# A change to a kernel

A Trainium2 kernel in Tile for eight cores. Each change is traced through the code before it is run; then its result is given, and at the end why.

## The inputs

From the reference program:

~~~python
D_MODEL = 2048
BATCH = 1
SEQ = 256
DEPTH = 1
GRID_W = 64
CTX_LEN = 256
NA_HEADS = 8
NA_HEAD_DIM = 128
NA_WIDTH = NA_HEADS * NA_HEAD_DIM
NA_KH_MAX = 8
NA_KW = 16
FT_GROUPS = 4
FT_GROUP_DIM = 128
FT_WIDTH = FT_GROUPS * FT_GROUP_DIM
POOL_WINDOWS = (2, 4, 8, 16)
POOL_GROUP_DIM = 128
POOL_WIDTH = len(POOL_WINDOWS) * POOL_GROUP_DIM
SC_WIDTH = 512
SC_CONV = 3
N_BRANCH = 4
IN_WIDTH = 3 * NA_WIDTH + FT_WIDTH + POOL_WIDTH + 3 * SC_WIDTH
D_FF = 256 * math.ceil(8 * D_MODEL / (3 * 256))
N_MOD = 6
RMS_EPS = 1e-6
kernel_name = 'hybrid_natten_fnet_pool_shortconv_dit'
_drawn_inputs = setup_float32
def setup_float32(seed: int = 0) -> dict:
    key = jax.random.key(0)
    ks = jax.random.split(key, 32)
    f32 = jnp.float32
    L = DEPTH
    D = D_MODEL
    def nrm(k, shape, scale):
        return jax.random.normal(k, shape, f32) * scale
    return {
        'x': nrm(ks[0], (BATCH, SEQ, D), 1.0),
        'c': nrm(ks[1], (BATCH, D), 1.0),
        'ctx': nrm(ks[2], (BATCH, CTX_LEN, D), 1.0),
        'c_ctx': nrm(ks[3], (D,), 1.0),
        'w_mod': nrm(ks[4], (L, D, N_MOD * D), D ** -0.5),
        'b_mod': nrm(ks[5], (L, N_MOD * D), 0.01),
        'norm1_w': 1.0 + nrm(ks[6], (L, D), 0.05),
        'w_in': nrm(ks[7], (L, D, IN_WIDTH), D ** -0.5),
        'q_norm_w': 1.0 + nrm(ks[8], (L, NA_HEAD_DIM), 0.05),
        'k_norm_w': 1.0 + nrm(ks[9], (L, NA_HEAD_DIM), 0.05),
        'rpb': nrm(ks[10], (L, NA_HEADS, 2 * NA_KH_MAX - 1, 2 * NA_KW - 1), 0.5),
        'w_pool': nrm(ks[11], (L, len(POOL_WINDOWS), POOL_GROUP_DIM, POOL_GROUP_DIM), POOL_GROUP_DIM ** -0.5),
        'pool_scale': 1.0 + nrm(ks[12], (L, POOL_WIDTH), 0.05),
        'conv_w': nrm(ks[13], (L, SC_CONV, SC_WIDTH), SC_CONV ** -0.5),
        'w_gate': nrm(ks[14], (L, N_BRANCH, D, D), D ** -0.5),
        'w_pa': nrm(ks[15], (L, NA_WIDTH, D), NA_WIDTH ** -0.5),
        'w_pb': nrm(ks[16], (L, FT_WIDTH, D), FT_WIDTH ** -0.5),
        'w_pc': nrm(ks[17], (L, POOL_WIDTH, D), POOL_WIDTH ** -0.5),
        'w_pd': nrm(ks[18], (L, SC_WIDTH, D), SC_WIDTH ** -0.5),
        'w_o': nrm(ks[19], (L, D, D), D ** -0.5),
        'norm2_w': 1.0 + nrm(ks[20], (L, D), 0.05),
        'w_ffn_gate': nrm(ks[21], (L, D, D_FF), D ** -0.5),
        'w_ffn_up': nrm(ks[22], (L, D, D_FF), D ** -0.5),
        'w_ffn_down': nrm(ks[23], (L, D_FF, D), D_FF ** -0.5),
    }
def setup_float32(seed=0):
    import zlib
    import numpy as np
    out = dict(_drawn_inputs(seed))
    spreads = {}
    factors = {'ctx': 2.671,
     'b_mod': 2.836,
     'q_norm_w': 8.0,
     'k_norm_w': 8.0,
     'rpb': 5.824,
     'pool_scale': 4.224,
     'norm2_w': 2.701}
    for name, (base, spread) in spreads.items():
        noise = np.random.default_rng([zlib.crc32(name.encode()), seed]).standard_normal(out[name].shape)
        drawn = base * np.exp(spread * noise) if base else spread * noise
        out[name] = jnp.asarray(drawn.astype(out[name].dtype))
    for name, factor in factors.items():
        out[name] = (out[name] * factor).astype(out[name].dtype)
    return out
def setup_inputs():
    return {k: jnp.asarray(v).astype(jnp.bfloat16) for k, v in setup_float32(0).items()}
~~~

## The kernel

This version passes the check below. Lines that stand in the diff are not repeated here, as marked.

~~~python
import math
from contextlib import ExitStack
import ml_dtypes
import numpy as np
import concourse.bass as bass
from concourse import mybir
BF = mybir.dt.bfloat16
F32 = mybir.dt.float32
ALU = mybir.AluOpType
ACT = mybir.ActivationFunctionType
AXL = mybir.AxisListType
ALL = ("core_a", "core_b", "hbm")
G8 = [list(range(8))]
EPS = 1e-6
NEG = -30000.0
LEAD = 2.4
# ... lines 17 to 25 stand in the diff
        "w_pa": (None, None, ALL),
        "w_pb": (None, None, ALL),
        "w_pc": (None, None, ALL),
        "w_pd": (None, None, ALL),
        "w_o": (None, None, ALL),
        "norm2_w": (None, ALL),
        "w_ffn_gate": (None, None, ALL),
        "w_ffn_up": (None, None, ALL),
        "w_ffn_down": (None, None, ALL),
    }
def _tables():
    L, C = 256, 128
    l = np.arange(L)
    c = np.arange(C)
    ang_l = 2 * np.pi * ((l[:, None] * l[None, :]) % L) / L
    ang_c = 2 * np.pi * ((c[:, None] * c[None, :]) % C) / C
    a1 = np.zeros((8, L, L))
    a2 = np.zeros((8, L, L))
    b1 = np.zeros((8, C, C))
    b2 = np.zeros((8, C, C))
    flags = np.zeros((8, 128, 2), np.float32)
    for r in range(4):
        a1[r] = np.cos(ang_l) / 16.0
        a2[r] = np.sin(ang_l) / 16.0
        b1[r] = np.cos(ang_c) / math.sqrt(C)
        b2[r] = -np.sin(ang_c) / math.sqrt(C)
        flags[r, :, 1] = 1.0
    for g, w in enumerate((2, 4, 8, 16)):
        m = np.zeros((L, L))
        for p in range(L):
            lo, hi = max(p - w // 2, 0), min(p - w // 2 + w, L)
            m[p, lo:hi] = 1.0 / (hi - lo)
            m[p, p] -= 1.0
        a1[4 + g] = m.T
        flags[4 + g, :, 0] = 1.0
    j = np.arange(64)
    cs = np.clip(j - 8, 0, 48)
    mask = np.where((j[None, :] >= cs[:, None]) & (j[None, :] < cs[:, None] + 16), 0.0, NEG)
    mask = np.concatenate([mask, mask], 0)
    bf = ml_dtypes.bfloat16
    ta = np.stack([a1, a2], 1).reshape(8, 2, 2, 128, L).transpose(0, 3, 1, 2, 4).reshape(8, 128, 1024)
    tb = np.stack([b1, b2], 1).transpose(0, 2, 1, 3).reshape(8, 128, 256)
    packed = np.concatenate([ta, tb, np.broadcast_to(mask, (8, 128, 64)), flags], 2)
    return dict(t_all=packed.astype(bf), t_id=np.eye(128).astype(bf))
def kernel(tc, ins, outs):
    nc = tc.nc
    v, s, g, te, sy = nc.vector, nc.scalar, nc.gpsimd, nc.tensor, nc.sync
    out = outs[0]
    tab = {k: nc.inline_tensor(a, name=k) for k, a in _tables().items()}
    scratch = nc.dram_tensor("rpb_scratch", [7, 64, 128], BF)
    def kp(ap, p=128):
        return ap.rearrange("(k p) c -> p k c", p=p)
    es = ExitStack()
    P = es.enter_context(tc.sbuf_pool(name="persist", bufs=1))
    PS = es.enter_context(tc.psum_pool(name="ps", bufs=1))
    def acc(name, shape, dt=F32):
        return PS.tile(shape, dt, name=name, tag="acc", bufs=4)
    def wk(name, shape, dt=F32):
# ... lines 84 to 92 stand in the diff
    xg2 = [W[:, 0:2064].rearrange("p (r f) -> p r f", r=8), W[:, 2064:4112].rearrange("p (r f) -> p r f", r=8)]
    brC = P.tile([64, 8, 256], BF, name="brC")
    brC2 = P.tile([128, 4, 256], BF, name="brC2")
    yg = [U[:, i * 2048:(i + 1) * 2048].rearrange("p (r f) -> p r f", r=8) for i in range(2)]
    ssg = P.tile([8, 256], F32, name="ssg")
# ... lines 98 to 104 stand in the diff
    R2 = P.tile([128, 16384], BF, name="R2")
    R3 = P.tile([128, 16384], BF, name="R3")
    win = R1[:, 0:11264].rearrange("p (k c) -> p k c", k=16)
    hcT = R1[:, 11264:15360].rearrange("p (k t) -> p k t", k=16)
    xr = R1[0:64, 15360:17408]
    xn = R1[0:64, 17408:19456]
    xs = R1[:, 19456:19968].rearrange("p (k t) -> p k t", k=16)
    cs_ = R1[:, 19968:20480].rearrange("p (k t) -> p k t", k=16)
    tabs = R1[:, 20480:21826]
    tA = tabs[:, 0:1024].rearrange("p (w t l) -> p w t l", w=2, t=2)
    tB = tabs[:, 1024:1280].rearrange("p (w c) -> p w c", w=2)
    msk = tabs[:, 1280:1344]
    flgb = tabs[:, 1344:1346]
    wgu = R1[:].rearrange("p (k c) -> p k c", k=16)
# ... lines 119 to 126 stand in the diff
    identf = P.tile([128, 128], F32, name="identf")
    early_cm = tc.sbuf_pool(name="early", bufs=1)
    E = early_cm.__enter__()
# ... lines 130 to 136 stand in the diff
    def send(dst, src, repeat=None, rearrange=None):
        sem = cc.sems[nsem[0]]
        nsem[0] += 1
        inc = cc.remote_dma_broadcast_einops(dst, src, remote_sem=sem, repeat=repeat, rearrange=rearrange)
        cc.wait_inc(sem, inc, acquire=[dst])
    stream = []
    SYNC = mybir.DependencyInfo(mybir.DependencyClass.Sync, mybir.DependencyReason.DATA)
    def load(eng, dst, src, cost):
        ins_ = eng.dma_start(out=dst, in_=src)
        behind = 0.0
        for prev, c_ in reversed(stream):
            if behind >= LEAD:
                tc.add_manual_dep(ins_.ins, prev.ins.name, SYNC, reason="stream")
# ... lines 150 to 167 stand in the diff
    nw = E.tile([4, 128], BF, name="nw")
    cwr = E.tile([3, 64], BF, name="cwr")
    g.dma_start(out=nw[0:1, :], in_=ins["q_norm_w"][:, :])
    g.dma_start(out=nw[1:2, :], in_=ins["k_norm_w"][:, :])
    g.dma_start(out=nw[2:4, :], in_=ins["norm2_w"][0].rearrange("(k p) -> k p", p=128))
    g.dma_start(out=cwr[:], in_=ins["conv_w"][0])
    uT = E.tile([64, 258], BF, name="uT")
    g.memset(uT[:], 0.0)
    ones = P.tile([128, 1], BF, name="ones")
# ... lines 177 to 185 stand in the diff
    for k in range(16):
        src = ins["w_in"][0, k * 128:(k + 1) * 128]
        load(sy, win[:, k, 0:512].rearrange("p (j c) -> p j c", j=4),
             src[:, 0:4096].rearrange("p (j c) -> p j c", j=4)[:, :, bass.ds(pid * 128, 128)], 0.73)
        load(sy, win[:, k, 512:704].rearrange("p (j c) -> p j c", j=3),
             src[:, 4096:5632].rearrange("p (j c) -> p j c", j=3)[:, :, bass.ds(pid * 64, 64)], 0.27)
    BR = (1, 2, 0, 3)
    for i in BR:
        for k in range(0, 16, 4):
            load(sy, wg[:, i, k:k + 4], kp(ins["w_gate"][0, i, k * 128:(k + 4) * 128]), 0.79)
        if i == 1:
            sy.dma_start(out=tabs, in_=tab["t_all"][bass.ds(pid, 1)].rearrange("o p c -> p (o c)"))
            sy.dma_start(out=wpl[:], in_=ins["w_pool"][0, bass.ds(pid % 4, 1)].rearrange("o p c -> p (o c)"))
            sy.dma_start(out=psr[:], in_=ins["pool_scale"][:, bass.ds((pid % 4) * 128, 128)])
        if i == 3:
            sy.dma_start(out=xo[:], in_=ins["x"][0, :, bass.ds(pid * 256, 256)].rearrange("(t p) c -> p t c", p=128))
    load(sy, wp[:, 8:12], kp(ins["w_pb"][0]), 0.79)
    load(sy, wp[:, 12:16], kp(ins["w_pc"][0]), 0.79)
# ... lines 204 to 222 stand in the diff
    rs = E.tile([64, 1], F32, name="rs")
    v.scalar_tensor_tensor(rs[:], ssq[:, 0:1], EPS, ssq[:, 1:2], ALU.add, ALU.add)
    g.tensor_tensor(rs[:], rs[:], mh[0:64, 0:1], ALU.pow)
    v.tensor_scalar(xn[:, 0:1024], xr[:, 0:1024], rs[:], None, ALU.mult)
    s.activation(xn[:, 1024:2048], xr[:, 1024:2048], ACT.Identity, scale=rs[:])
    for h in range(2):
        pxt = wk(f"pxt{h}", [128, 8, 64], BF)
        for k in range(8):
            te.transpose(pxt[:, k, :], xn[:, (h * 8 + k) * 128:(h * 8 + k + 1) * 128], ident[0:64, 0:64])
# ... lines 232 to 252 stand in the diff
    bias_t = E.tile([128, 2, 4, 64], BF, name="bias_t")
    g.dma_start(out=scratch[:, :, :], in_=pad[:, None, :].broadcast_to([7, 64, 128]))
    for rr in range(4):
        src = bass.AP(scratch, (3 - rr) * 8192 + 63, [[127, 64], [8192, 4], [1, 64]])
        g.dma_start(out=bias_t[(rr % 2) * 64:(rr % 2) * 64 + 64, rr // 2], in_=src)
    v.tensor_copy(identf[:], ident[:])
    pnw = wk("pnw", [128, 4], BF)
    te.transpose(pnw[:], nw[:], ident[0:4, 0:4])
    pcw = wk("pcw", [64, 4], BF)
    te.transpose(pcw[:, 0:3], cwr[:], ident[0:3, 0:3])
    nwT = P.tile([128, 4], F32, name="nwT")
    v.tensor_copy(nwT[:], pnw[:])
    qks = E.tile([128, 1], F32, name="qks")
# ... lines 266 to 280 stand in the diff
    for k in range(16):
        st, sp = k == 0, k == 15
        for t in range(2):
            te.matmul(psA[t][:], hT[:, k, t * 128:(t + 1) * 128], win[:, k, 0:512], start=st, stop=sp)
            te.matmul(psB[:, t, :], hT[:, k, t * 128:(t + 1) * 128], win[:, k, 512:704], start=st and t == 0, stop=sp,
                      skip_group_check=True)
        for t in range(2):
            te.matmul(psC[:, t, :], hcT[:, k, t * 128:(t + 1) * 128], win[:, k, 128:384], start=st and t == 0, stop=sp,
                      skip_group_check=True)
    th = {}
    def gate_mm(i, ct):
        pg = wk(f"pg{i}{ct}", [128, 256])
        for k in range(16):
            te.matmul(pg[:], wg[:, i, k, ct * 128:(ct + 1) * 128], hT[:, k, :], start=(k == 0), stop=(k == 15))
        return pg
    def gate_act(i, ct, pg):
        if i not in th:
            th[i] = P.tile([128, 2, 256], BF, name=f"th{i}")
        s.activation(th[i][:, ct], pg[:], ACT.Tanh, scale=0.5)
    ss = E.tile([128, 6], F32, name="ss")
    jk = E.tile([128, 128], F32, name="jk")
    fx = E.tile([128, 2, 128], BF, name="fx")
    sv = E.tile([128, 2, 128], BF, name="sv")
    uu = E.tile([128, 2, 64], BF, name="uu")
    vv = E.tile([128, 4, 128], BF, name="vv")
    for t in range(2):
        s.activation(jk[:], psA[t][:, 0:128], ACT.Square, scale=128.0 ** -0.5, accum_out=ss[:, t:t + 1])
        s.activation(jk[:], psA[t][:, 128:256], ACT.Square, scale=128.0 ** -0.5, accum_out=ss[:, 2 + t:3 + t])
    for t in range(2):
        s.activation(jk[:], psC[:, t, 0:128], ACT.Square, scale=128.0 ** -0.5, accum_out=ss[:, 4 + t:5 + t])
    v.tensor_copy(sv[:], psB[:, :, 0:128])
    v.tensor_tensor(uu[:], psB[:, :, 128:192], sv[:, :, 0:64], ALU.mult)
    for t in range(2):
        v.tensor_copy(fx[:, t], psA[t][:, 384:512])
    rq = E.tile([128, 6], F32, name="rq")
    v.tensor_scalar(rq[:], ss[:], EPS, None, ALU.add)
    g.tensor_tensor(rq[:], rq[:], mh[:, 0:6], ALU.pow)
    for t in range(2):
        s.copy(vv[:, t], psA[t][:, 256:384])
    s.copy(vv[:, 2:4], psC[:, :, 128:256])
    qn = E.tile([128, 2, 128], BF, name="qn")
    kn = E.tile([128, 4, 128], BF, name="kn")
    for t in range(2):
        v.tensor_scalar(qn[:, t], psA[t][:, 0:128], rq[:, t:t + 1], None, ALU.mult)
        v.tensor_scalar(kn[:, t], psA[t][:, 128:256], rq[:, 2 + t:3 + t], None, ALU.mult)
        v.tensor_scalar(kn[:, 2 + t], psC[:, t, 0:128], rq[:, 4 + t:5 + t], None, ALU.mult)
    pu = wk("pu", [64, 2, 256], BF)
    for t in range(2):
        te.transpose(pu[:, 0, t * 128:(t + 1) * 128], uu[:, t], ident[:])
        te.transpose(pu[:, 1, t * 128:(t + 1) * 128], sv[:, t, 64:128], ident[:])
    pps = wk("pps", [128, 2], BF)
    te.transpose(pps[:, 0:1], psr[:], ident[0:1, 0:1])
    flg = E.tile([128, 2], F32, name="flg")
    v.tensor_copy(flg[:], flgb)
    v.scalar_tensor_tensor(tB[:, 0, :], wpl[:], flg[:, 0:1], tB[:, 0, :], ALU.mult, ALU.add)
    fscl = E.tile([128, 1], F32, name="fscl")
    v.scalar_tensor_tensor(fscl[:], pps[:, 0:1], flg[:, 0:1], flg[:, 1:2], ALU.mult, ALU.add)
    v.tensor_tensor(bias_t[:].rearrange("p t a c -> p (t a) c"), bias_t[:].rearrange("p t a c -> p (t a) c"),
                    msk[:, None, :].broadcast_to([128, 8, 64]), ALU.add)
    pg10 = gate_mm(1, 0)
    pw = acc("pw", [128, 2, 256])
    for w in range(2):
        for t in range(2):
            te.matmul(pw[:, w], fx[:, t], tA[:, w, t, :], start=(w == 0 and t == 0), stop=(t == 1), skip_group_check=True)
    pws = E.tile([128, 2, 256], BF, name="pws")
    s.copy(pws[:], pw[:])
    gate_act(1, 0, pg10)
    pq = acc("pq", [128, 256], BF)
    for t in range(2):
        te.transpose(pq[:, t * 128:(t + 1) * 128], qn[:, t], ident[:])
    pk = acc("pk", [128, 512], BF)
    for t in range(4):
        te.transpose(pk[:, t * 128:(t + 1) * 128], kn[:, t], ident[:])
    qT = E.tile([128, 256], BF, name="qT")
    kT = E.tile([128, 512], BF, name="kT")
    v.tensor_scalar(qT[:], pq[:], qks[:], None, ALU.mult)
    v.tensor_copy(kT[:], pk[:])
    y0 = E.tile([64, 256], F32, name="y0")
    yc = E.tile([64, 256], BF, name="yc")
    v.tensor_copy(uT[:, 1:257], pu[:, 0, :])
    v.tensor_scalar(y0[:], uT[:, 1:257], cw[:, 1:2], None, ALU.mult)
    v.scalar_tensor_tensor(y0[:], uT[:, 0:256], cw[:, 0:1], y0[:], ALU.mult, ALU.add)
    v.scalar_tensor_tensor(y0[:], uT[:, 2:258], cw[:, 2:3], y0[:], ALU.mult, ALU.add)
    v.tensor_tensor(yc[:], y0[:], pu[:, 1, :], ALU.mult)
    send(brC[:], yc[:], repeat="R p f -> S p R f")
    pf2 = acc("pf2", [128, 256])
    for w in range(2):
        te.matmul(pf2[:], tB[:, w, :], pws[:, w], start=(w == 0), stop=(w == 1))
    fo = E.tile([128, 256], BF, name="fo")
    s.activation(fo[:], pf2[:], ACT.Identity, scale=fscl[:])
    send(brF, fo[:], repeat="R p f -> S p R f")
    pg11 = gate_mm(1, 1)
    Sp = []
    for t in range(2):
        sp_ = acc(f"S{t}", [128, 512])
        te.matmul(sp_[:], qT[:, t * 128:(t + 1) * 128], kT[:], start=True, stop=False, skip_group_check=True)
        te.matmul(sp_[:, 0:256], ident[:], bias_t[:, t].rearrange("p a c -> p (a c)"), start=False, stop=True,
                  skip_group_check=True)
        Sp.append(sp_)
    gate_act(1, 1, pg11)
    pg20 = gate_mm(2, 0)
    pT = E.tile([128, 4, 256], BF, name="pT")
    nm = E.tile([128, 2], F32, name="nm")
    es_ = E.tile([128, 2], F32, name="es_")
    ri = E.tile([128, 2], F32, name="ri")
    pf = [E.tile([128, 512], F32, name=f"pf{t}") for t in range(2)]
    pb = [E.tile([128, 512], BF, name=f"pb{t}") for t in range(2)]
    for t in range(2):
        v.tensor_reduce(nm[:, t:t + 1], Sp[t][:], AXL.X, ALU.max, negate=True)
    for t in range(2):
        s.activation(pf[t][:], Sp[t][:], ACT.Exp, bias=nm[:, t:t + 1], accum_out=es_[:, t:t + 1])
    for t in range(2):
        v.reciprocal(ri[:, t:t + 1], es_[:, t:t + 1])
        v.tensor_scalar(pb[t][:], pf[t][:], ri[:, t:t + 1], None, ALU.mult)
    gate_act(2, 0, pg20)
    pg21 = gate_mm(2, 1)
    gate_act(2, 1, pg21)
    for t in range(2):
        ppt = acc(f"ppt{t}", [128, 4, 128], BF)
        for j in range(4):
            te.transpose(ppt[:, j, :], pb[t][:, j * 128:(j + 1) * 128], ident[:])
        v.tensor_copy(pT[:, :, t * 128:(t + 1) * 128], ppt[:])
    pxo = wk("pxo", [128, 2, 256], BF)
    for t in range(2):
        for co in range(2):
            te.transpose(pxo[:, co, t * 128:(t + 1) * 128], xo[:, t, co * 128:(co + 1) * 128], ident[:])
    xoT = P.tile([128, 2, 256], BF, name="xoT")
    v.tensor_copy(xoT[:], pxo[:])
    pg00 = gate_mm(0, 0)
    gate_act(0, 0, pg00)
    po = acc("po", [128, 256])
    for j in range(4):
        te.matmul(po[:], vv[:, j], pT[:, j, :], start=(j == 0), stop=(j == 3))
    oT = E.tile([128, 256], BF, name="oT")
    v.tensor_copy(oT[:], po[:])
    send(brH, oT[:], repeat="R p f -> S p R f")
    for h in range(2):
        g.dma_start(out=brC2[h * 64:(h + 1) * 64], in_=brC[:, h::2, :])
    gate_act(0, 1, gate_mm(0, 1))
    for ct in range(2):
        gate_act(3, ct, gate_mm(3, ct))
    def br_chunks(i):
        if i == 0:
            return [(wp[:, r], brH[:, r, :]) for r in range(8)]
        if i == 1:
            return [(wp[:, 8 + r], brF[:, r, :]) for r in range(4)]
        if i == 2:
            return [(wp[:, 12 + r], brF[:, 4 + r, :]) for r in range(4)]
        return [(wp[:, 16 + q], brC2[:, q, :]) for q in range(4)]
    for hf in range(2):
        tk = slice(hf * 128, (hf + 1) * 128)
        a = P.tile([128, 2, 128], F32, name="ya", tag="ya", bufs=2)
        ys = P.tile([128, 2, 128], BF, name="ys", tag="ys", bufs=2)
        for n, i in enumerate(BR):
            pb_ = wk(f"pb_{i}{hf}", [128, 2, 128])
            ch = br_chunks(i)
            for ct in range(2):
                for q, (w_, x_) in enumerate(ch):
                    te.matmul(pb_[:, ct], w_[:, ct * 128:(ct + 1) * 128], x_[:, tk], start=(q == 0 and ct == 0),
                              stop=(q == len(ch) - 1), skip_group_check=True)
            if n == 0:
                v.scalar_tensor_tensor(a[:], th[i][:, :, tk], 1.0, pb_[:], ALU.add, ALU.mult)
            else:
                b_ = P.tile([128, 2, 128], F32, name="yb", tag="yb", bufs=2)
# ... lines 445 to 463 stand in the diff
    v.tensor_scalar(g1h[:], m2[:, 0, :], 0.5, None, ALU.mult)
    early_cm.__exit__(None, None, None)
    late_cm = tc.sbuf_pool(name="late", bufs=1, reuse_waits="tile")
    Lp = late_cm.__enter__()
    wdn = ins["w_ffn_down"][0]
# ... lines 469 to 482 stand in the diff
    load_gu(384, 704)
    for h in range(2):
        load(sy, wdm[h * 64:(h + 1) * 64], srcm[h, 640:704], 0.4)
    load_down(3)
# ... lines 487 to 493 stand in the diff
    sq = Lp.tile([128, 2, 256], BF, name="sq")
    x1s = [Lp.tile([128, 2, 129 - hf], BF, name=f"x1s{hf}") for hf in range(2)]
    v.tensor_copy(x1s[0][:, :, 128], m2[:, 1, :])
    for hf in range(2):
        tk = slice(hf * 128, (hf + 1) * 128)
        psO = acc(f"psO{hf}", [128, 2, 128])
        for co in range(2):
            for ct in range(2):
                for r in range(8):
                    te.matmul(psO[:, co], wo[:, 2 * r + ct, co * 128:(co + 1) * 128], yg[hf][:, r, ct * 128:(ct + 1) * 128],
                              start=(co == 0 and ct == 0 and r == 0), stop=(ct == 1 and r == 7), skip_group_check=True)
        for co in range(2):
            v.scalar_tensor_tensor(x1T[:, co, tk], psO[:, co], g1h[:, co:co + 1], xoT[:, co, tk], ALU.mult, ALU.add)
            v.tensor_scalar(x1s[hf][:, co, 0:128], x1T[:, co, tk], A2[:, co:co + 1], None, ALU.mult)
        send(xg2[hf], x1s[hf][:].rearrange("p c t -> p (c t)"), repeat="R p f -> S p R f")
        s.activation(sq[:, :, tk], x1T[:, :, tk], ACT.Square)
    pss = acc("pss", [1, 256])
    for co in range(2):
        te.matmul(pss[:], ones[:, 0:1], sq[:, co], start=(co == 0), stop=(co == 1))
    sss = Lp.tile([1, 256], F32, name="sss")
    v.tensor_copy(sss[:], pss[:])
    send(ssg[:], sss[:], repeat="R p f -> S (R p) f")
    px1 = acc("px1", [128, 2, 256])
    x1k = Lp.tile([128, 2, 256], F32, name="x1k")
    for t in range(2):
        for co in range(2):
            te.transpose(px1[:, t, co * 128:(co + 1) * 128], x1T[:, co, t * 128:(t + 1) * 128], identf[:])
    s.copy(x1k[:], px1[:])
    def mm_gu(ps, c0, hf):
        n = 0
        w_ = 129 - hf
        for ct in range(2):
            for r in range(8):
                te.matmul(ps[:, hf * 129:hf * 129 + w_], wgu[:, 2 * r + ct, c0:c0 + 128], xg2[hf][:, r, ct * w_:(ct + 1) * w_],
                          start=(n == 0 and hf == 0), stop=(n == 15), skip_group_check=True)
# ... lines 529 to 548 stand in the diff
            pd.append(acc(f"pd{t}", [128, 256]))
            for q in range(4):
# ... lines 551 to 562 stand in the diff
            mm_gu(ps_, c0, hf)
        if hf == 0:
            pst = acc("pst", [128, 2])
            for t in range(2):
                te.matmul(pst[:, t:t + 1], ssg[:, t * 128:(t + 1) * 128], onesf[:, 0:1], start=True, stop=True)
            r2c = Lp.tile([128, 2], F32, name="r2c")
            v.tensor_scalar(r2c[:], pst[:], 1.0 / 2048.0, EPS, ALU.mult, ALU.add)
            g.tensor_tensor(r2c[:], r2c[:], mh[:, 0:2], ALU.pow)
    pr2 = acc("pr2", [128, 256])
    for t in range(2):
        te.matmul(pr2[:, t * 128:(t + 1) * 128], r2c[:, t:t + 1].broadcast_to([128, 128]), identf[:], start=True, stop=True)
    s.copy(r2[:].rearrange("p (h c) -> p h c", h=2)[:, :, 0:128], pr2[:].rearrange("p (h c) -> p h c", h=2))
    am = Lp.tile([64, 256], BF, name="am")
    evac(first[0][0], first[0][0], 64, 64, am[:])
    send(actm[:], am[:], repeat="R p f -> S p R f")
# ... lines 578 to 616 stand in the diff
        v.tensor_tensor(o2[:], o1[:], x1k[:, t], ALU.add)
        send(fin[:, t], o2[:], repeat="R p f -> S p R f")
        sy.dma_start(out=out[0, t * 128:(t + 1) * 128, :], in_=fin[:, t].rearrange("p r f -> p (r f)"))
    late_cm.__exit__(None, None, None)
    es.close()
~~~

## The check

Each version is built for the chip and then run in the instruction-level simulator with its race detector on. The run must end, and the outputs must be finite and agree with the reference within bounds. A version can fail by a data race, a semaphore race, a deadlock, NaN or inf, wrong values, a read of memory that it has not written, or a refusal by the build. The simulator fills memory that was never written with NaN and refuses most reads of bytes that still belong to an earlier tile. Tile gives a tile its slot at its first write; tiles of one tag take their slots in the order in which the code first writes them, while other ready work may be reordered; a deadlock over slots is found when the kernel is built.

## Change 1, to the kernel above

~~~diff
--- before.py
+++ after.py
@@ -17,9 +17,6 @@
 def input_shard_spec():
     return {
         "ctx": (None, ALL, None),
-        "c": (None, ALL),
-        "c_ctx": (ALL,),
-        "w_mod": (None, ALL, None),
         "rpb": (None, ALL, None, None),
         "conv_w": (None, None, ALL),
         "w_gate": (None, None, None, ALL),
@@ -84,9 +81,7 @@
         return PS.tile(shape, dt, name=name, tag="wk", bufs=4)
     U = P.tile([128, 10240], BF, name="U")
     V = P.tile([128, 4096], BF, name="V")
-    m1g = P.tile([128, 8, 64], F32, name="m1g")
-    m2g = P.tile([128, 8, 6], F32, name="m2g")
-    m2h = P.tile([128, 8, 2], F32, name="m2h")
+    m1g = P.tile([128, 8, 8], F32, name="m1g")
     W = P.tile([128, 4112], BF, name="W")
     brF = W[:, 0:2048].rearrange("p (r f) -> p r f", r=8)
     brH = W[:, 2048:4096].rearrange("p (r f) -> p r f", r=8)
@@ -98,7 +93,8 @@
     actm, actm2 = brC, brC2
     xg = U[:, 0:4096].rearrange("p (r f) -> p r f", r=8)
     cg = U[:, 4096:8192].rearrange("p (r f) -> p r f", r=8)
-    actg = U[:, 0:10240].rearrange("p (j r f) -> p j r f", j=5, r=8)
+    actg = U[:, 0:8192].rearrange("p (j r f) -> p j r f", j=4, r=8)
+    actl = [U[:, 8192 + i * 1024:9216 + i * 1024].rearrange("p (r f) -> p r f", r=8) for i in range(2)]
     hT = V[:].rearrange("p (k t) -> p k t", k=16)
     fin = V[:].rearrange("p (t r f) -> p t r f", t=2, r=8)
     R1 = P.tile([128, 22528], BF, name="R1")
@@ -119,8 +115,7 @@
     wg = R2[:].rearrange("p (i k c) -> p i k c", i=4, k=16)
     wd = R2[:, 0:10240].rearrange("p (r j c) -> p r j c", r=8, j=5)
     wdm = R2[:, 10240:11264].rearrange("p (q c) -> p q c", q=4)
-    wm1 = R3[:, 0:8192].rearrange("p (k c) -> p k c", k=2)
-    wm2 = [R3[:, o:o + 4096].rearrange("p (k c) -> p k c", k=2) for o in (8192, 12288, 0, 4096)]
+    wm = [R3[:, o:o + 4096].rearrange("p (k c) -> p k c", k=16) for o in (0, 4096, 8192, 12288, 0, 4096)]
     wp = P.tile([128, 20, 256], BF, name="wp")
     wo = P.tile([128, 16, 256], BF, name="wo")
     ident = P.tile([128, 128], BF, name="ident")
@@ -130,7 +125,7 @@
     es.enter_context(tc.manual_schedule())
     cc = es.enter_context(tc.collective(
         replica_groups=G8,
-        shared_outs=[U[:], V[:], W[:], m1g[:], m2g[:], m2h[:], brC[:], ssg[:]],
+        shared_outs=[U[:], V[:], W[:], m1g[:], brC[:], ssg[:]],
         sems=22,
     ))
     nsem = [0]
@@ -150,18 +145,25 @@
                 break
             behind += c_
         stream.append((ins_, cost))
-    c4 = E.tile([4, 128], BF, name="c4")
-    s.dma_start(out=c4[0:2, :], in_=ins["c"][0].rearrange("(k p) -> k p", p=128))
-    s.dma_start(out=c4[2:4, :], in_=ins["c_ctx"].rearrange("(k p) -> k p", p=128))
-    sy.dma_start(out=xr[32:64, :], in_=ins["ctx"][0])
+    c4 = E.tile([32, 128], BF, name="c4")
+    s.dma_start(out=c4[0:16, :], in_=ins["c"][0].rearrange("(k p) -> k p", p=128))
+    s.dma_start(out=c4[16:32, :], in_=ins["c_ctx"].rearrange("(k p) -> k p", p=128))
+    s.dma_start(out=xr[32:64, :], in_=ins["ctx"][0])
     pid = sy.partition_id()
     sy.dma_start(out=xr[0:32, :], in_=ins["x"][0, bass.ds(pid * 32, 32), :])
+    def load_mod(m):
+        for k in range(0, 16, 4):
+            load(sy, wm[m][:, k:k + 4], kp(ins["w_mod"][0, k * 128:(k + 4) * 128, bass.ds(pid * 256 + m * 2048, 256)]), 0.79)
+    load_mod(0)
+    load_mod(1)
+    rows = E.tile([28, 128], BF, name="rows")
+    for i in range(2):
+        sy.dma_start(out=rows[i * 6:i * 6 + 6, :],
+                     in_=ins["b_mod"][0].rearrange("(m z) -> m z", m=6)[:, bass.ds(pid * 256 + i * 128, 128)])
     mh = P.tile([128, 8], F32, name="mh")
     g.memset(mh[:], -0.5)
     g.dma_start(out=ident[:], in_=tab["t_id"][:, :])
-    rows = E.tile([112, 128], BF, name="rows")
-    g.dma_start(out=rows[0:96, :], in_=ins["b_mod"][0].rearrange("(k p) -> k p", p=128))
-    g.dma_start(out=rows[96:112, :], in_=ins["norm1_w"][0].rearrange("(k p) -> k p", p=128))
+    g.dma_start(out=rows[12:28, :], in_=ins["norm1_w"][0].rearrange("(k p) -> k p", p=128))
     pad = E.tile([7, 128], BF, name="pad")
     g.memset(pad[:], 0.0)
     g.dma_start(out=pad[:, 48:79], in_=ins["rpb"][0, 0, 4:11, :])
@@ -177,9 +179,6 @@
     g.memset(ones[:], 1.0)
     onesf = P.tile([8, 1], F32, name="onesf")
     g.memset(onesf[:], 1.0)
-    for q in range(4):
-        load(s, wm1[:, q % 2, (q // 2) * 2048:(q // 2) * 2048 + 2048],
-             ins["w_mod"][0, (q % 2) * 128:(q % 2) * 128 + 128, (q // 2) * 2048:(q // 2) * 2048 + 2048], 1.57)
     wpl = E.tile([128, 128], BF, name="wpl")
     psr = E.tile([1, 128], BF, name="psr")
     xo = E.tile([128, 2, 256], BF, name="xo")
@@ -204,19 +203,14 @@
     for k in range(0, 8, 4):
         load(sy, wp[:, k:k + 4], kp(ins["w_pa"][0, k * 128:(k + 4) * 128]), 0.79)
     load(sy, wp[:, 16:20], kp(ins["w_pd"][0]), 0.79)
-    def load_mod(m):
-        for k in range(2):
-            for h in range(2):
-                load(sy, wm2[m][:, k, h * 1024:(h + 1) * 1024],
-                     ins["w_mod"][0, k * 128:(k + 1) * 128, 4096 + m * 2048 + h * 1024:5120 + m * 2048 + h * 1024], 0.79)
-    th4 = E.tile([4, 128], F32, name="th4")
+    th4 = E.tile([32, 128], F32, name="th4")
     s.activation(th4[:], c4[:], ACT.Tanh, scale=0.5)
-    sl4 = E.tile([4, 128], BF, name="sl4")
+    sl4 = E.tile([32, 128], BF, name="sl4")
     v.scalar_tensor_tensor(sl4[:], th4[:], 1.0, c4[:], ALU.add, ALU.mult)
-    pc = wk("pc", [128, 4], BF)
-    te.transpose(pc[:], sl4[:], ident[0:4, 0:4])
-    sT = P.tile([128, 4], BF, name="sT")
-    v.tensor_scalar(sT[:], pc[:], 0.5, None, ALU.mult)
+    pc = wk("pc", [128, 32], BF)
+    te.transpose(pc[:], sl4[:], ident[0:32, 0:32])
+    sT = P.tile([128, 2, 16], BF, name="sT")
+    v.tensor_scalar(sT[:].rearrange("p v k -> p (v k)"), pc[:], 0.5, None, ALU.mult)
     ssq = E.tile([64, 2], F32, name="ssq")
     s.activation(xn[:, 0:1024], xr[:, 0:1024], ACT.Square, scale=1.0 / math.sqrt(2048.0), accum_out=ssq[:, 0:1])
     v.tensor_tensor_reduce(xn[:, 1024:2048], xr[:, 1024:2048], xr[:, 1024:2048], 1.0 / 2048.0, 0.0, ALU.mult, ALU.add, ssq[:, 1:2])
@@ -232,21 +226,24 @@
         v.tensor_copy(xs[:, h * 8:h * 8 + 8], pxt[:, :, 0:32])
         s.copy(cs_[:, h * 8:h * 8 + 8], pxt[:, :, 32:64])
     send(xg, xs.rearrange("p k t -> p (k t)"), repeat="R p f -> S p R f")
-    prow = wk("prow", [128, 112], BF)
-    te.transpose(prow[:], rows[:], ident[0:112, 0:112])
-    bT = P.tile([128, 96], F32, name="bT")
-    v.tensor_scalar(bT[:], prow[:, 0:96], 0.125, None, ALU.mult)
+    prow = wk("prow", [128, 28], BF)
+    te.transpose(prow[:], rows[:], ident[0:28, 0:28])
+    bT = P.tile([128, 2, 6], F32, name="bT")
+    v.tensor_copy(bT[:].rearrange("p i m -> p (i m)"), prow[:, 0:12])
     n1T = E.tile([128, 16], F32, name="n1T")
-    v.tensor_copy(n1T[:], prow[:, 96:112])
-    pm1 = wk("pm1", [128, 32, 2])
-    for d in range(32):
-        for k in range(2):
-            te.matmul(pm1[:, d, :], wm1[:, k, d * 128:(d + 1) * 128], sT[:, k:4:2], start=(k == 0), stop=(k == 1))
-    m1s = E.tile([128, 32, 2], F32, name="m1s")
-    v.tensor_tensor(m1s[:], pm1[:], bT[:, 0:32, None].broadcast_to([128, 32, 2]), ALU.add)
-    send(m1g[:], m1s[:].rearrange("p d v -> p (d v)"), repeat="R p f -> S p R f")
+    v.tensor_copy(n1T[:], prow[:, 12:28])
+    def mod_mm(ps, m, nv):
+        for i in range(2):
+            for k in range(16):
+                te.matmul(ps[:, i, :], wm[m][:, k, i * 128:(i + 1) * 128], sT[:, 0:nv, k], start=(k == 0), stop=(k == 15))
+    pm1 = wk("pm1", [128, 2, 2, 2])
+    for m in range(2):
+        mod_mm(pm1[:, m], m, 2)
+    m1s = E.tile([128, 2, 2, 2], F32, name="m1s")
+    v.tensor_tensor(m1s[:], pm1[:], bT[:, :, 0:2].rearrange("p i m -> p m i")[:, :, :, None].broadcast_to([128, 2, 2, 2]), ALU.add)
+    send(m1g[:], m1s[:].rearrange("p m i v -> p (m i v)"), repeat="R p f -> S p R f")
     send(cg, cs_.rearrange("p k t -> p (k t)"), repeat="R p f -> S p R f")
-    for m in range(3):
+    for m in range(2, 5):
         load_mod(m)
     for k in range(0, 16, 4):
         load(sy, wo[:, k:k + 4], kp(ins["w_o"][0, k * 128:(k + 4) * 128]), 0.79)
@@ -266,15 +263,15 @@
     v.scalar_tensor_tensor(qks[:], nwT[:, 0:1], 128.0 ** -0.5, nwT[:, 1:2], ALU.mult, ALU.mult)
     cw = E.tile([64, 3], F32, name="cw")
     v.tensor_copy(cw[:], pcw[:, 0:3])
-    m1 = E.tile([128, 32, 2], F32, name="m1")
-    v.tensor_reduce(m1[:].rearrange("p d v -> p (d v)"), m1g[:].rearrange("p r c -> p c r"), AXL.X, ALU.add)
+    m1v = m1g[:].rearrange("p r (m i v) -> p r m i v", m=2, i=2)
     A1 = E.tile([128, 16, 2], F32, name="A1")
-    v.scalar_tensor_tensor(A1[:], m1[:, 16:32, :], 1.0, n1T[:, :, None].broadcast_to([128, 16, 2]), ALU.add, ALU.mult)
+    v.scalar_tensor_tensor(A1[:].rearrange("p (r i) v -> p r i v", i=2), m1v[:, :, 1], 1.0,
+                           n1T[:].rearrange("p (r i) -> p r i", i=2)[:, :, :, None].broadcast_to([128, 8, 2, 2]), ALU.add, ALU.mult)
     for k in range(16):
         v.tensor_scalar(hT[:, k, :].rearrange("p (r t) -> p r t", r=8), xg[:, :, k * 32:(k + 1) * 32],
-                        A1[:, k, 0:1], m1[:, k, 0:1], ALU.mult, ALU.add)
+                        A1[:, k, 0:1], m1v[:, k // 2, 0, k % 2, 0:1], ALU.mult, ALU.add)
         s.activation(hcT[:, k, :].rearrange("p (r t) -> p r t", r=8), cg[:, :, k * 32:(k + 1) * 32],
-                     ACT.Identity, scale=A1[:, k, 1:2], bias=m1[:, k, 1:2])
+                     ACT.Identity, scale=A1[:, k, 1:2], bias=m1v[:, k // 2, 0, k % 2, 1:2])
     psA = [acc(f"psA{t}", [128, 512]) for t in range(2)]
     psB = acc("psB", [128, 2, 192])
     psC = acc("psC", [128, 2, 256])
@@ -445,19 +442,11 @@
                 v.scalar_tensor_tensor(b_[:], th[i][:, :, tk], 1.0, pb_[:], ALU.add, ALU.mult)
                 v.tensor_tensor(ys[:] if n == 3 else a[:], a[:], b_[:], ALU.add)
         send(yg[hf], ys[:].rearrange("p c t -> p (c t)"), repeat="R p f -> S p R f")
-    def mod_mm(ps, m):
-        for d in range(16):
-            for k in range(2):
-                te.matmul(ps[:, d:d + 1], wm2[m][:, k, d * 128:(d + 1) * 128], sT[:, k:k + 1], start=(k == 0), stop=(k == 1))
-    pm2 = acc("pm2", [128, 3, 16])
+    pm2 = acc("pm2", [128, 3, 2, 1])
     for m in range(3):
-        mod_mm(pm2[:, m], m)
-    m2s = P.tile([128, 8, 3, 2], F32, name="m2s")
-    v.tensor_tensor(m2s[:].rearrange("p r m i -> p m r i"), pm2[:].rearrange("p m (r i) -> p m r i", i=2),
-                    bT[:, 32:80].rearrange("p (m r i) -> p m r i", m=3, i=2), ALU.add)
-    send(m2g[:], m2s[:].rearrange("p r m i -> p r (m i)"), rearrange="R P S F -> S P R F")
+        mod_mm(pm2[:, m], m + 2, 1)
     m2 = P.tile([128, 3, 2], F32, name="m2")
-    v.tensor_reduce(m2[:].rearrange("p m i -> p (m i)"), m2g[:].rearrange("p r c -> p c r"), AXL.X, ALU.add)
+    v.tensor_tensor(m2[:], pm2[:, :, :, 0], bT[:, :, 2:5].rearrange("p i m -> p m i"), ALU.add)
     A2 = P.tile([128, 2], F32, name="A2")
     v.scalar_tensor_tensor(A2[:], m2[:, 2, :], 1.0, nwT[:, 2:4], ALU.add, ALU.mult)
     g1h = P.tile([128, 2], F32, name="g1h")
@@ -469,14 +458,14 @@
     srcm = wdn.rearrange("(q h z) c -> h z q c", q=4, h=2)
     srcd = wdn.rearrange("(r w) c -> w r c", r=8)
     def load_gu(lo, hi):
-        for k0 in range(0, 16, 4):
-            gs = ins["w_ffn_gate"][0, k0 * 128:(k0 + 4) * 128]
-            us = ins["w_ffn_up"][0, k0 * 128:(k0 + 4) * 128]
-            load(sy, wgu[:, k0:k0 + 4, lo:hi], kp(gs[:, lo:hi]), 0.79 * (hi - lo) / 256)
+        for k0 in range(0, 16, 2):
+            gs = ins["w_ffn_gate"][0, k0 * 128:(k0 + 2) * 128]
+            us = ins["w_ffn_up"][0, k0 * 128:(k0 + 2) * 128]
+            load(sy, wgu[:, k0:k0 + 2, lo:hi], kp(gs[:, lo:hi]), 0.39 * (hi - lo) / 256)
             if hi == 704:
-                load(sy, wgu[:, k0:k0 + 4, 704:768], kp(us[:, 640:704]), 0.4)
+                load(sy, wgu[:, k0:k0 + 2, 704:768], kp(us[:, 640:704]), 0.2)
             up = min(hi, 640)
-            load(sy, wgu[:, k0:k0 + 4, 768 + lo:768 + up], kp(us[:, lo:up]), 0.79 * (up - lo) / 256)
+            load(sy, wgu[:, k0:k0 + 2, 768 + lo:768 + up], kp(us[:, lo:up]), 0.39 * (up - lo) / 256)
     def load_down(j):
         for r in range(0, 8, 4):
             load(sy, wd[:, r:r + 4, j, :], srcd[j * 128:(j + 1) * 128, r:r + 4], 0.79)
@@ -487,7 +476,7 @@
     load_gu(0, 384)
     load_down(4)
     load_down(0)
-    load_mod(3)
+    load_mod(5)
     load_down(1)
     load_down(2)
     x1T = Lp.tile([128, 2, 256], F32, name="x1T")
@@ -529,20 +518,24 @@
                 n += 1
     r2 = Lp.tile([128, 258], F32, name="r2")
     g.memset(r2[:], 1.0)
-    def evac(pgt, put, up, np_, dst):
-        tg = Lp.tile([128, 258], F32, name="tg", tag="tg", bufs=2)
-        v.tensor_tensor(tg[0:np_, 0:257], pgt[0:np_, 0:257], r2[0:np_, 0:257], ALU.mult)
-        b1_ = Lp.tile([128, 1], F32, name="b1_", tag="b1_", bufs=2)
-        v.tensor_scalar(b1_[0:np_], tg[0:np_, 128:129], 0.5, None, ALU.mult)
-        tt = Lp.tile([128, 258], F32, name="tt", tag="tt", bufs=2)
-        s.activation(tt[0:np_, 0:257], tg[0:np_, 0:257], ACT.Tanh, scale=0.5, bias=b1_[0:np_])
-        zg = Lp.tile([128, 258], F32, name="zg", tag="zg", bufs=2)
-        s.activation(zg[0:np_, 0:257], tg[0:np_, 0:257], ACT.Identity, bias=tg[0:np_, 128:129])
-        tu = Lp.tile([128, 258], F32, name="tu", tag="tu", bufs=2)
-        v.tensor_tensor(tu[0:np_, 0:257], put[up:up + np_, 0:257], r2[up:up + np_, 0:257], ALU.mult)
-        v.scalar_tensor_tensor(tt[0:np_, 0:257], tt[0:np_, 0:257], 1.0, zg[0:np_, 0:257], ALU.add, ALU.mult)
-        two = lambda z: z[0:np_].rearrange("p (h c) -> p h c", h=2)[:, :, 0:128]
-        v.scalar_tensor_tensor(dst.rearrange("p (h c) -> p h c", h=2), two(tu), tu[0:np_, 128:129], two(tt), ALU.add, ALU.mult)
+    def tiles(n_):
+        return [Lp.tile([128, 258], F32, name=n2, tag=n2, bufs=2) for n2 in ("tg", "tt", "zg", "tu")]
+    def evac(pgt, put, up, np_, dst, lo=0, hi=257, tl=None):
+        tg, tt, zg, tu = tl or tiles(0)
+        c_ = slice(lo, hi)
+        v.tensor_tensor(tg[0:np_, c_], pgt[0:np_, c_], r2[0:np_, c_], ALU.mult)
+        if lo == 0:
+            v.tensor_scalar(tg[0:np_, 257:258], tg[0:np_, 128:129], 0.5, None, ALU.mult)
+        s.activation(tt[0:np_, c_], tg[0:np_, c_], ACT.Tanh, scale=0.5, bias=tg[0:np_, 257:258])
+        s.activation(zg[0:np_, c_], tg[0:np_, c_], ACT.Identity, bias=tg[0:np_, 128:129])
+        v.tensor_tensor(tu[0:np_, c_], put[up:up + np_, c_], r2[up:up + np_, c_], ALU.mult)
+        v.scalar_tensor_tensor(tt[0:np_, c_], tt[0:np_, c_], 1.0, zg[0:np_, c_], ALU.add, ALU.mult)
+        if hi - lo == 257:
+            two = lambda z: z[0:np_].rearrange("p (h c) -> p h c", h=2)[:, :, 0:128]
+            dst = dst.rearrange("p (h c) -> p h c", h=2)
+        else:
+            two = lambda z: z[0:np_, lo:lo + 128]
+        v.scalar_tensor_tensor(dst, two(tu), tu[0:np_, 128:129], two(tt), ALU.add, ALU.mult)
     pd = []
     def down_mixed():
         for t in range(2):
@@ -551,12 +544,14 @@
                 te.matmul(pd[t][:], actm2[:, q, t * 128:(t + 1) * 128], wdm[:, q, :], start=(q == 0), stop=False)
     def down(j, t, last=False):
         for r in range(8):
-            te.matmul(pd[t][:], actg[:, j, r, t * 128:(t + 1) * 128], wd[:, r, j, :], start=False, stop=(last and r == 7))
+            te.matmul(pd[t][:], actl[t][:, r, :] if last else actg[:, SLOT[j], r, t * 128:(t + 1) * 128], wd[:, r, j, :],
+                      start=False, stop=(last and r == 7))
     JS = (3, 4, 0, 1, 2)
+    SLOT = {j: n for n, j in enumerate(JS)}
     def act_out(j, pgt, put):
         aj = Lp.tile([128, 256], BF, name=f"aj{j}")
         evac(pgt, put, 0, 128, aj[:])
-        send(actg[:, j], aj[:], repeat="R p f -> S p R f")
+        send(actg[:, SLOT[j]], aj[:], repeat="R p f -> S p R f")
     first = [(wk(n_, [128, 258]), c0) for n_, c0 in (("pmx", 640), ("pgt3", 384), ("put3", 1152))]
     for hf in range(2):
         for ps_, c0 in first:
@@ -578,39 +573,41 @@
     act_out(3, first[1][0], first[2][0])
     for h in range(2):
         g.dma_start(out=actm2[h * 64:(h + 1) * 64], in_=actm[:, h::2, :])
-    for n, j in enumerate(JS[1:]):
+    for n, j in enumerate(JS[1:4]):
         pgt = wk(f"pgt{j}", [128, 258])
         put = wk(f"put{j}", [128, 258])
         for ps_, c0 in ((pgt, j * 128), (put, 768 + j * 128)):
             for hf in range(2):
                 mm_gu(ps_, c0, hf)
         act_out(j, pgt, put)
-        if n == 1:
-            down_mixed()
-            for t in range(2):
-                down(3, t)
-        if n == 2:
-            for t in range(2):
-                down(4, t)
-            pm3 = acc("pm3", [128, 16])
-            mod_mm(pm3[:], 3)
-            g2s = Lp.tile([128, 16], F32, name="g2s")
-            v.tensor_tensor(g2s[:], pm3[:], bT[:, 80:96], ALU.add)
-            send(m2h[:], g2s[:].rearrange("p (r i) -> p r i", i=2), rearrange="R P S F -> S P R F")
-    for t in range(2):
-        down(0, t)
+    down_mixed()
+    for j in JS[:3]:
+        for t in range(2):
+            down(j, t)
+    jl = JS[4]
+    pgt = wk("pgtl", [128, 258])
+    put = wk("putl", [128, 258])
+    tl = tiles(0)
+    al = Lp.tile([128, 2, 128], BF, name="al")
+    for hf in range(2):
+        for ps_, c0 in ((pgt, jl * 128), (put, 768 + jl * 128)):
+            mm_gu(ps_, c0, hf)
+        evac(pgt, put, 0, 128, al[:, hf], hf * 129, 129 + hf * 128, tl)
+        send(actl[hf], al[:, hf], repeat="R p f -> S p R f")
+    pm3 = acc("pm3", [128, 2, 1])
+    mod_mm(pm3[:], 5, 1)
     g2h = Lp.tile([128, 2], F32, name="g2h")
-    v.tensor_reduce(g2h[:], m2h[:].rearrange("p r c -> p c r"), AXL.X, ALU.add)
+    v.tensor_tensor(g2h[:], pm3[:, :, 0], bT[:, :, 5], ALU.add)
     v.tensor_scalar(g2h[:], g2h[:], 0.5, None, ALU.mult)
+    down(JS[3], 0)
     pg2 = acc("pg2", [128, 256])
     for co in range(2):
         te.matmul(pg2[:, co * 128:(co + 1) * 128], g2h[:, co:co + 1].broadcast_to([128, 128]), identf[:], start=True, stop=True)
     g2b = Lp.tile([128, 256], F32, name="g2b")
     s.copy(g2b[:], pg2[:])
-    for t in range(2):
-        down(1, t)
-    for t in range(2):
-        down(2, t, last=True)
+    down(JS[3], 1)
+    for t in range(2):
+        down(jl, t, last=True)
         o1 = Lp.tile([128, 256], F32, name=f"o1{t}")
         v.tensor_tensor(o1[:], pd[t][:], g2b[:], ALU.mult)
         o2 = Lp.tile([128, 256], BF, name=f"o2{t}")
~~~

### Trace

1. The diff, hunk by hunk.
 - Spec: `c`, `c_ctx`, `w_mod` are no longer sharded.
 - `m1g` shrinks to [128,8,8]; `m2g` and `m2h` go, also from `shared_outs`.
 - `actg` becomes 4 slots in U[0:8192]; `actl` is two 1024-column views at U 8192 and 9216.
 - `wm1`/`wm2` become six `wm` views of R3 at 0, 4096, 8192, 12288, 0, 4096.
 - `c4`, `th4`, `sl4` get 32 rows, `rows` 28; `load_mod` moves early onto `sy`.
 - `sT` is [128,2,16], `bT` is [128,2,6], and `mod_mm` contracts over 16 chunks.
 - A1, hT and hcT read `m1v`; m2 is computed locally.
 - `load_gu` steps by 2.
 - `evac` gains lo, hi and tl; the last FFN tile is split by half; the down calls move.

2. Does each core compute the right modulation columns? `load_mod` takes rows `(k p)` and columns `pid*256 + m*2048`, 256 wide. The largest end is 7*256 + 5*2048 + 256 = 12288, exactly the width. `wm[m][:, k, i*128:...]` is a [128,128] stationary operand and `sT[:, 0:nv, k]` a [128,nv] moving one. `c4` rows 0..15 are c and 16..31 are c_ctx; the transpose gives columns (v k), so sT[p,0,k] is c at k*128+p, the row held by wm. The contraction is now complete on each core, so dropping both the cross-core reduction and the factor 0.125 on the bias is consistent.

3. Biases: `rows[i*6 + m]` receives b_mod at m*2048 + pid*256 + i*128 + p. `prow[:, 0:12]` copied as (i m) matches `bT`; norm1_w sits in rows 12..27 and columns 12..27. All 28 rows are written before the transpose, 12 by `sy` and 16 by `g`. In `m1s` the `p i m -> p m i` view agrees with `pm1[:, m]` and the output [m,i,v].

4. First modulation use: `m1g` receives eight floats per rank, and `m1v` splits them as r, m, i, v. Hidden chunk k is 2r+i. For k=0 the bias is rank 0, i=0; for k=7 rank 3, i=1; for k=15 rank 7, i=1. `m1v[:, k // 2, 0, k % 2]` picks these, and A1 uses m=1, the scale. The old slice 16:32 was that same scale block.

5. Are the operand patterns legal? For `m1s`, the bias view has free steps 1, 6, 0 with counts 2, 2, 2. The old `m2s` write also used three uncollapsible free dimensions with `tensor_tensor`. The A1 `scalar_tensor_tensor` is new with three written dimensions: m1v steps 8, 2, 1 collapse to (8 of 8, 4 of 1), n1T collapses to (16 of 1, 2 of 0), and the output is contiguous. Each operand alone therefore needs two. The Trainium skill gives three 3-D patterns for the tensor_tensor layout and does not state this instruction's limit, so a small build risk remains.

6. PSUM groups in pm1: four groups of two columns run in turn, each starting at k==0. The Trainium skill's PSUM page says a first matmul clears the bank's bits but not its data. A finished group keeps its sums, and none is resumed after another's start. pm2 (six groups of one column) and pm3 (two) follow the same sequence. Closed.

7. R3 reuse: wm[4] covers wm[0] and wm[5] covers wm[1]. `load_mod(2..4)` is written after the pm1 matmuls, so the overwrite is a tracked write after read. Can the `sy` queue block on itself? Mods 0 and 1 stand at its head; pm1 needs those, `ident` from `g` and c4 from `s`, nothing behind load_mod(4). Mod 5 is loaded in the late part and read only at pm3. No cycle.

8. Second modulation: pm2 uses `m + 2`, so m2 holds modulations 2, 3, 4, as the old 4096 + m*2048 did, and its bias slice is 2:5. pm3 uses wm[5] with bias 5, and g2h keeps the factor 0.5. Both land on this core's 256 columns, as before, where the removed sends delivered them. No remaining printed line reads m2g or m2h.

9. Sends: printed ones are xg, m1g, cg, brC, brF, brH, yg twice, xg2 twice, ssg, actm, four act_out, two actl, two fin. That is 20, within `sems=22`.

10. Could a peer overwrite yg while it is read? Slots 0 and 1 now lie on yg[0] and yg[1]. A peer's j=3 send follows its `mm_gu` for both halves, which reads xg2 from all ranks. Each rank's xg2[hf] comes after psO of that half, the last reader of yg[hf]. Hence every reader is finished before any sender can begin. Slots 2 and 3 cover cg, consumed at hcT much earlier. U[8192:10240] has no other printed user than actl.

11. Split evac, half 0: lo=0, hi=129 writes columns 0..128, then column 257 as half of column 128. Half 1: lo=129, hi=257 reads biases at 257 and 128 and `tu` 128, all from half 0 in the same `tl` tiles. r2 is 1 at column 128. `two` gives 0:128, then 129:257, matching `al[:, hf]`. In the full call (0 to 257), column 257 of tg is again written before Tanh reads it, and pgt column 257 is never read.

12. Half 1 matmuls write the bank of pgt while half 0 is evacuated: is that a collision? The Trainium skill's PSUM page makes simultaneous same-bank access an error. Program order puts evac's reads before the matmuls on the same tile, and Tile orders same-bank accesses of two engines in one tensor, so TensorE waits. Half 1 has no start; half 0's start cleared the bank's bits, and columns 129..256 are overwritten at n=0, then accumulated. Nothing re-clears them.

13. Down projection: pd starts in `down_mixed`, then j runs 3, 4, 0, then 1, then 2. Slots are 3→0, 4→1, 0→2, 1→3; j=2 reads actl[t] [128,128] per rank with `wd[:, r, 2]`. All five are added and stop comes last. pm3 and pg2 are separate acc tiles; with pd0 and pd1 they make four live at most, and earlier acc tiles have finished readers.

14. tg, tt, zg, tu have two buffers per tag; the last set waits only for evac of j=0, already issued. `load_gu` by 2 covers the same 16 chunks and columns. SBUF use falls in persist by the removed buffers; `al` adds 512 bytes while the b1_, g2s and aj2 tiles leave.

15. The checks produced no certain failure. The riskiest new access is the half-1 write into the bank being evacuated, closed by Tile's same-bank ordering; the remaining doubt is the A1 operand's dimensions at build. The forecast is a pass.

Verdict before the run: it passes the check (chance of passing: 85 in 100).

### Result

The version failed with a data race.

~~~text
concourse.bass_interp.WorkerRaceCondition: Worker process crashed during simulation: 1 (exit code 1), 2 (exit code 1), 3 (exit code 1), 4 (exit code 1), 5 (exit code 1), 6 (exit code 1), 7 (exit code 1), 8 (exit code 1)
Worker 1 raised bass_rust.RaceCondition: Multi-core race on W_103: prior op issued by core 0, current op issued by core 2 (detected on core 0)
WRITE(W_103) without proper synchronization with prior op READ(W_103) which is core 0 PE instruction #784, but this WRITE is only synchronized with core 0 PE instructions through #770.
Prior Instruction I-848 :  PE Matmult out=[dt.float32@pb_11_841_set+128:[[256, 128], [1, 128]]] in=[dt.bfloat16@W_103_set+640:[[4112, 128], [1, 128]], dt.bfloat16@wp_110_set+2688:[[5120, 128], [1, 128]]] start_tensor_calc=False stop_tensor_calc=False tile_size=(128, 128) tile_position=(0, 0) ldweights=False  layer=timed_kernel
Current Instruction I-1102 :  PL RemoteDMABroadcastHostgenTriggerAnt wait:S[DVE_88]>=85 out=[dt.bfloat16@W_103_set:[[4112, 128], [1, 2064]]] in=[dt.bfloat16@x1s0_1062_set:[[258, 128], [1, 258]]] contiguous_bytes=516 remote_sem=109 remote_sem_name=collective_8_88 local_sem_update=SyncUpdate(sync_type='semaphore', id=144, ant_name='DMAHOSTGEN1_88', update_mode='sem-add-imm', update_value=16, update_reg=None) src_stride_d=0 src_stride_i=262144 src_stride_j=0 dst_stride_s=516 dst_stride_i=262144 dst_stride_j=0 dim_i=128 dim_j=1 dst_shared=False cce=0 cce_dtype=0 replica_group_size=8 port_peer_only [cut]
Prior Instruction Traceback:
File "kernel.py", line 436, in kernel
te.matmul(pb_[:, ct], w_[:, ct * 128:(ct + 1) * 128], x_[:, tk], start=(q == 0 and ct == 0),
Current Instruction Traceback:
File "kernel.py", line 497, in kernel
send(xg2[hf], x1s[hf][:].rearrange("p c t -> p (c t)"), repeat="R p f -> S p R f")
~~~

## Trying a fix

The prior op is core 0's PE matmul in `pb_[:, ct]`: W offset 640 is `brF` rank 2, second token half, and `wp` offset 2688 is row 10, `ct=1`, so branch i=1 in pass hf=1. The current op is core 2's first `send(xg2[hf]` onto W[0:2064]. Core 2's `psO` for half 0 needs every `yg[0]`, which proves only the half-0 branch reads; #784 lies beyond #770. Formerly `x1s` needed `m2`, reduced from every core's `m2g`, sent after a PE product written behind both branch passes. The change made `m2` local and dropped that barrier. `xg2[0]` needs a place whose remote readers `yg[0]` already proves finished. V is one: `hT`'s last readers, the gate matmuls, precede both passes. `xg2[1]` stays in W, since `yg[1]` proves pass hf=1.

~~~diff
--- before.py
+++ after.py
@@ -86,5 +86,5 @@
     brF = W[:, 0:2048].rearrange("p (r f) -> p r f", r=8)
     brH = W[:, 2048:4096].rearrange("p (r f) -> p r f", r=8)
-    xg2 = [W[:, 0:2064].rearrange("p (r f) -> p r f", r=8), W[:, 2064:4112].rearrange("p (r f) -> p r f", r=8)]
+    xg2 = [V[:, 0:2064].rearrange("p (r f) -> p r f", r=8), W[:, 2064:4112].rearrange("p (r f) -> p r f", r=8)]
     brC = P.tile([64, 8, 256], BF, name="brC")
     brC2 = P.tile([128, 4, 256], BF, name="brC2")
~~~

V is already shared and 4096 columns wide, so no space or semaphore is added. The new overlap is with `fin`: a peer's `fin[:, 0]` waits for `actl[0]` from all ranks, each sent after that rank's last half-0 `mm_gu`; `fin[:, 1]` follows `actl[1]`. The `actg` and `actm` reuses still stand behind the full xg2 exchange. A second fault in the split evac or the moved down calls, hidden by this one, is the remaining risk. Chance of passing: 87 in 100.

The patched version passed the check.

The run confirms that `xg2[0]` in V closes the reported race and that no second fault shows in the simulator; the patched version was not run on a chip. The patch cures the fault: every rank's `hT` reads precede the `yg[0]` that a sender of `xg2[0]` needs. It adds no wait and gives up no early send or other part of the change. V now serves `hT`, `xg2[0]` and `fin` in turn. The printed code shows no other place to mend.

## Why change 1 failed

The deciding rule is the message's: a remote write into reused bytes needs order after the peer's last read of them, and here that order has to reach the sender by something received from that peer, directly or through other cores. Before the change the reduction of `m2g` supplied it: all eight pushes stood behind both branch passes, and `g1h` and `A2` made `x1s` wait for them.

On a chip only the checker objects, as far as the print shows: core 0's hf=1 reads wait on no peer, while core 2 must receive `yg[0]`, run its own hf=1 branches and psO first. That is a timing margin, not an order; not run.

The trace in hindsight. Step 8 stopped short at a sentence that is true of the values: "Both land on this core's 256 columns, as before, where the removed sends delivered them." It checked the values and looked for leftover readers of `m2g`, but never asked what the eight-core exchange had ordered. Step 10 asked the peer-overwrite question for `U` only. No step visited `W`, whose `brF` and `brH` views stand in the second hunk's context and whose `xg2` views are the kernel's next printed line.

The order could be traced in print: `send(yg[hf], ...)` sits inside the hf loop, so `yg[0]` leaves without waiting for the hf=1 reads. `yg[1]` does follow them, but nothing on the way to `x1s[0]` or its send accesses `yg[1]`, so its `cc.wait_inc` does not hold them. Step 15's claim that the riskiest access was the write into the bank being evacuated therefore missed the real one.

Recounts hold: 20 sends, columns ending at 12288, 28 rows, the `wm` overlaps, the buffer rotation in step 14. Step 10's argument about `yg` also stands, since `xg2[hf]` follows psO of that half, and the patched version still relies on it.

To carry over. When a change removes an exchange between cores, list the later remote writes that the exchange held back, and for each reused destination name the message, or the chain of messages, that proves every peer's last read is done.
